# A change to a kernel

A Trainium2 kernel in Tile. Each change is traced through the code before it is run; then its result is given, and at the end why.

## The inputs

From the reference program:

~~~python
D_MODEL = 1024
BATCH = 1
SEQ = 256
DEPTH = 1
N_MEM = 256
EPS = 1e-6
GLA_HEADS = 4
GLA_DK = D_MODEL // 16
GLA_DV = D_MODEL // 8
GLA_RANK = 16
GLA_GATE_NORMALIZER = 16.0
GLA_CHUNK = 64
MOBA_HEADS = 4
MOBA_DH = D_MODEL // 16
MOBA_BLOCK = 256
MOBA_TOPK = 3
MOBA_QBLOCK = 128
MEM_HEADS = 4
MEM_DH = D_MODEL // 16
GLA_QK_W = GLA_HEADS * GLA_DK
GLA_V_W = GLA_HEADS * GLA_DV
MOBA_W = MOBA_HEADS * MOBA_DH
MEM_W = MEM_HEADS * MEM_DH
D_MIX = GLA_V_W + MOBA_W + MEM_W
IN_SPLITS = (GLA_QK_W, GLA_QK_W, GLA_V_W, GLA_V_W, GLA_RANK, MOBA_W, MOBA_W, MOBA_W, MEM_W)
D_IN = sum(IN_SPLITS)
N_GROUPS = 4
EXPERTS_PER_GROUP = 8
N_EXPERTS = N_GROUPS * EXPERTS_PER_GROUP
MOE_TOPK = 2
MOE_FF = D_MODEL // 2
MOE_BLOCK = 128
DEPTH_2 = 2
N_MIXERS = 2
N_ATTN_LAYERS = (DEPTH_2 + 1) // 2
N_SSM_LAYERS = DEPTH_2 // 2
HEAD_DIM = 64
N_HEADS = D_MODEL // (2 * HEAD_DIM)
Q_BLOCK = 128
REL_BUCKETS = 32
REL_MAX_DIST = 128
GROUP_CH = 16
GROUPS = D_MODEL // GROUP_CH
SSM_STATE = 64
def setup_inputs(seed=0):
    out = dict(first_inputs(seed))
    for name, value in second_inputs(seed + 1).items():
        if name != "x":
            out[name + "_2"] = value
    return out
def setup_inputs(seed=0):
    import zlib
    import numpy as np
    out = dict(_drawn_inputs(seed))
    spreads = {}
    factors = {'mem_norm_g': 8.0,
     'gla_out_norm_g': 22.44,
     'moba_q_norm_g': 31.181,
     'moba_k_norm_g': 27.407,
     'mem_q_norm_g': 8.0,
     'mem_k_norm_g': 8.0,
     'b_router_group': 51.615,
     'b_router_expert': 24.718,
     'ssm_lam_re_2': 200.0,
     'ssm_c_re_2': 123.528,
     'ssm_c_im_2': 124.536,
     'ssm_b_glu_2': 64.0,
     'b_gla_gk': 3.259,
     'ffn_norm_g': 7.601,
     'attn_subln_g_2': 43.768,
     'ssm_lam_im_2': 33.328,
     'ssm_log_dt_2': 37.248,
     'ssm_b_re_2': 45.736,
     'ssm_b_im_2': 45.584,
     'norm_g_2': 8.0,
     'attn_lam_2': 8.0,
     'rel_bias_2': 5.897,
     'ple_w_gate_2': 3.753}
    for name, (base, spread) in spreads.items():
        noise = np.random.default_rng([zlib.crc32(name.encode()), seed]).standard_normal(out[name].shape)
        drawn = base * np.exp(spread * noise) if base else spread * noise
        out[name] = jnp.asarray(drawn.astype(out[name].dtype))
    for name, factor in factors.items():
        out[name] = (out[name] * factor).astype(out[name].dtype)
    return out
~~~

## The kernel

This version passes the check below. Parts that the changes do not touch are left out, as marked.

~~~python
import math
from contextlib import nullcontext
import numpy as np
import concourse.bass as bass
from concourse import mybir
F32 = mybir.dt.float32
F32R = mybir.dt.float32r
BF = mybir.dt.bfloat16
I32 = mybir.dt.int32
AF = mybir.ActivationFunctionType
OP = mybir.AluOpType
AX = mybir.AxisListType
P = 128
# ... lines 14 to 16 left out
NE = 32
# ... lines 18 to 26 left out
def _units(w, nk, cols):
    k, c = w.shape
    assert c == cols
# ... lines 30 to 73 left out
def layout(i):
# ... lines 75 to 103 left out
    gu = np.empty((NE, 4, P, 2, 4, 2, P), np.float32)
    gu[..., 0, :] = g.reshape(NE, 4, 2, P, 4, P).transpose(0, 1, 3, 2, 4, 5)
    gu[..., 1, :] = u.reshape(NE, 4, 2, P, 4, P).transpose(0, 1, 3, 2, 4, 5)
    moe = np.empty((NE, 6, P, 2048), np.float32)
    moe[:, :4] = gu.reshape(NE, 4, P, 2048)
    moe[:, 4:] = d.reshape(NE, 4, P, 2, 512).transpose(0, 3, 2, 1, 4).reshape(NE, 2, P, 2048)
# ... lines 110 to 147 left out
    for l in range(2):
        ple.append(_units(i["ple_w_proj_2"][l], 2, 1024))
        wgt = i["ple_w_gate_2"][l]
        for hh in range(2):
            ple.append(_units(np.ascontiguousarray(wgt[:, 512 * hh:512 * hh + 512]), 4, 512))
# ... lines 153 to 175 left out
class Build:
# ... lines 177 to 181 left out
        V = self.nc.vector
# ... lines 183 to 199 left out
        V.scalar_tensor_tensor(t, t, RS_B, t, op0=OP.add, op1=OP.mult)
        V.scalar_tensor_tensor(w, t, RS_C, w, op0=OP.add, op1=OP.mult)
# ... lines 202 to 206 left out
        V.scalar_tensor_tensor(w, t, 1.5, w, op0=OP.add, op1=OP.mult)
        return w
    def squares(self, halves):
        ss = self.sm.tile([P, 2], F32, name="ss2", tag="ss2", bufs=4)
        for h in range(2):
            self.last = self.nc.scalar.activation(self.junk[:, 0:512], halves[h], AF.Square, accum_out=ss[:, h:h + 1])
# ... lines 213 to 234 left out
    def mm3(self, ps, act, ak, w, wk, c0, c1, first, last, pin=lambda i: i):
# ... lines 236 to 238 left out
        pin(nc.tensor.matmul(ps, hi[:, ak, :], whi[:, c0:c1], start=first, stop=False))
        pin(nc.tensor.matmul(ps, hi[:, ak, :], wlo[:, c0:c1], start=False, stop=False))
        pin(nc.tensor.matmul(ps, lo[:, ak, :], whi[:, c0:c1], start=False, stop=last))
# ... lines 242 to 281 left out
    def run(self):
        nc, tc, a = self.nc, self.tc, self.a
        from contextlib import ExitStack
        with ExitStack() as es:
# ... lines 286 to 288 left out
            self.dr = es.enter_context(tc.tile_pool(name="dr", bufs=1, space=bass.MemoryType.DRAM))
# ... lines 290 to 322 left out
    def acc(self, name="acc"):
        return self.ps.tile([P, 512], F32, name=name, tag="acc", bufs=4)
# ... lines 325 to 328 left out
    def block1(self):
# ... lines 330 to 412 left out
        def block(b):
            pss = [self.acc() if b == 1 else self.mmt() for _ in range(2)]
# ... lines 415 to 420 left out
        pss = [self.acc(), self.acc()]
# ... lines 422 to 478 left out
    def block1_out(self):
# ... lines 480 to 483 left out
        pss = [[self.acc(), self.acc()] for _ in range(2)]
        act = [[z[:, :, t * P:(t + 1) * P] for z in self.mix] for t in range(2)]
        def part(t, hh, w, k, first, last):
            self.mm3(pss[t][hh], act[t], k, w, k % 2, hh * 512, hh * 512 + 512, first, last)
        for i, k0 in ((0, 6), (1, 4)):
            w = self.split(ws[i], (2, 1024))
            for k in (k0, k0 + 1):
                for t in range(2):
                    for hh in range(2):
                        part(t, hh, w, k, k == 6, False)
# ... lines 494 to 496 left out
        for t in range(2):
# ... lines 498 to 500 left out
            for k in range(4):
                for hh in range(2):
                    part(t, hh, w[k // 2], k, False, k == 3)
            for hh in range(2):
                c = slice(hh * 512, (hh + 1) * 512)
                xs = self.x[t][:, c]
                nc.vector.tensor_tensor(xs, xs, pss[t][hh], OP.add)
                nc.scalar.activation(pss[t][hh], xs, AF.Square, accum_out=ss[:, hh:hh + 1])
                pt = self.tpt()
                for k in range(4):
                    nc.tensor.transpose(pt[:, k * P:(k + 1) * P], xs[:, k * P:(k + 1) * P], self.ident)
                nc.vector.tensor_copy(xT[:, 4 * hh:4 * hh + 4, :], pt.rearrange("p (a b) -> p a b", a=4))
                for k in range(4 * hh, 4 * hh + 4):
# ... lines 514 to 519 left out
    def prefetch(self, done, rings, eng=None, end=6 * NE):
        while len(self.units) < end:
            n = len(self.units)
            r = "a" if n >= 6 * (NE - 1) else CYCLE[n % len(CYCLE)]
# ... lines 524 to 526 left out
            if len(ring) >= size and ring[-size] >= done + (n == 6 * NE - 1):
# ... lines 528 to 562 left out
    def attn(self, kind, t, vs, dist):
        nc, b1, sm, V = self.nc, self.b1, self.sm, self.nc.vector
# ... lines 565 to 567 left out
        sp = [self.acc("s").rearrange("p (h k) -> p h k", h=2) for _ in range(2)]
# ... lines 569 to 599 left out
        po = self.acc("po")
# ... lines 601 to 612 left out
    def gla_prep(self, qk, lrT, wgk, rx):
# ... lines 614 to 629 left out
        for t in range(2):
            pc = self.acc("pc")
# ... lines 632 to 657 left out
    def gla_state(self, am, v):
        nc, b1, sm, V = self.nc, self.b1, self.sm, self.nc.vector
        mask = self.C("lt").bitcast(I32).unsqueeze(1).to_broadcast([P, 2, P])
        for t in range(2):
            ts_ = slice(t * P, (t + 1) * P)
            for m in range(2):
                r0 = 64 * m
                pa = self.acc("pa")
# ... lines 666 to 687 left out
        nc, b1, sm, V = self.nc, self.b1, self.sm, self.nc.vector
# ... lines 689 to 720 left out
    def moe(self):
        nc, mo = self.nc, self.mo
        tc, L, rs, V = self.tc, self.L, self.rs, self.nc.vector
# ... lines 724 to 773 left out
        V.memset(zero, 0.0)
        nc.tensor.matmul(pg1[:, 0:8 * CAP], zero[:, 0:P], zero, start=True, stop=False, skip_group_check=True)
        pin = tc.keep_in_program_order
        wz = mo.tile([P, 1024], BF, name="wz", tag="yhi", bufs=2)
        V.memset(wz[:, 0:512], 0.0)
        wps = self.acc("warm")
        for t in range(2):
            c = slice(32 * t, 32 * t + 32)
            pin(nc.tensor.matmul(pr[:, c], tri, ob[:, t, :], start=True, stop=t == 0))
            if t:
                pin(nc.tensor.matmul(pr[:, c], one, ob[:, 0, :], start=False, stop=True))
            self.warm(wz[:, 0:512], 2, wps, pin)
            V.scalar_tensor_tensor(pos[:, t, :], pr[:, c], 1.0, ob[:, t, :], op0=OP.add, op1=OP.mult)
            OH = one_hot(0, (t,), OH)
            for k in range(8):
                pin(nc.tensor.matmul(pg1[:, k * CAP:(k + 1) * CAP], self.x[t][:, k * P:(k + 1) * P], OH[:, t, 0, :],
                                     start=False, stop=t == 1, skip_group_check=True))
            if t == 0:
                self.warm(wz[:, 0:512], 7, wps, pin)
        nc.tensor.matmul(pr[:, 64:96], one, ob[:, 0, :], start=True, stop=False)
        nc.tensor.matmul(pr[:, 64:96], one, ob[:, 1, :], start=False, stop=True)
        def gained(dst, src, k0, n):
            V.tensor_tensor(dst, src.rearrange("p (a b) -> p a b", a=4),
                            self.p1("ffn_g")[:, k0:k0 + 4].unsqueeze(2).to_broadcast([P, 4, n]), OP.mult)
        slots, g = T("slots", [2, 32]), T("g", [2, 2])
        def slot_values():
            V.tensor_tensor(g[:, 1, :], mm[:, 1, :], mm[:, 0, :], OP.subtract)
            nc.scalar.activation(g[:, 1, :], g[:, 1, :], AF.Exp)
            V.tensor_scalar(g[:, 0, :], g[:, 1, :], 1.0, None, op0=OP.add)
            V.tensor_tensor(g[:, 0, :], g[:, 0, :], pg, OP.mult)
            V.reciprocal(g[:, 0, :], g[:, 0, :])
            V.tensor_tensor(g[:, 1, :], g[:, 1, :], g[:, 0, :], OP.mult)
            sl4 = self.C("slot4")
            psl = self.tpt("psl")
            ss = mo.tile([P, 4, P], F32, name="sl", tag="yhi", bufs=2)
            gs = mo.tile([P, 4, 2, 32], F32, name="gr", tag="yhi", bufs=2)
            for k in range(2):
                for t in range(2):
                    u, r_ = S("u", [32]), S("r_")
                    V.tensor_tensor(u, pr[:, 32 * t:32 * t + 32], oh[k][:, t, :], OP.mult)
                    V.tensor_reduce(r_, u, AX.X, OP.add)
                    s = ss[:, 2 * k + t]
                    V.tensor_scalar(s, sl4, r_, None, op0=OP.is_equal)
                    gr_ = gs[:, 2 * k + t]
                    V.tensor_scalar(gr_[:, 0, :], oh[k][:, t, :], g[:, k, t:t + 1], None, op0=OP.mult)
                    V.tensor_scalar(gr_[:, 1, :], oh[k][:, t, :], rs[t], None, op0=OP.mult)
                    nc.tensor.matmul(psl[:, 0:64], s, gr_.rearrange("p a e -> p (a e)"), start=k + t == 0, stop=k + t == 2)
            V.tensor_copy(slots, psl[:, 0:64].rearrange("p (a e) -> p a e", a=2))
        xg = mo.tile([P, 8, CAP], F32, name="xg1", tag="ylo", bufs=2)
        for h in range(2):
            gained(xg[:, 4 * h:4 * h + 4, :], pg1[:, 128 * h:128 * h + 128], 4 * h, CAP)
        def gather_steps(oh_of, n, x):
            xg = mo.tile([P, 8, n], F32, name="xg", tag="ylo" if n == CAP else "xg",
                         bufs=2 if n == CAP else 1)
            xt = []
            for half in range(2):
                c = slice(half * 512, half * 512 + 512)
                pt = self.tpt("pgx")
                for t in range(2):
                    nc.tensor.matmul(pt[:n, :], oh_of(t), x[t][:, c], start=t == 0, stop=t == 1)
                xt.append(mo.tile([P, 512], F32, name="xt", tag="yhi", bufs=2))
                if half == 0:
                    nc.scalar.activation(xt[half][:n, :], pt[:n, :], AF.Copy)
                else:
                    V.tensor_copy(xt[half][:n, :], pt[:n, :])
                yield
            for half in range(2):
                pt = self.tpt("pgx")
                for k in range(4):
                    nc.tensor.transpose(pt[:, k * n:(k + 1) * n], xt[half][:n, k * P:(k + 1) * P], self.ident[:n, :n])
                gained(xg[:, 4 * half:4 * half + 4, :], pt[:, 0:4 * n], 4 * half, n)
                yield xg
        def gather(oh_of, n, x):
            for xg in gather_steps(oh_of, n, x):
                pass
            return xg
        def expert(units, xg, s0, ohT, cols, acc, behind=None, mid=None):
            up = self.mmt("up")
            for k in range(8):
                u = units(k // 2).rearrange("p (k j c) -> p k j c", k=2, j=4)
# ... lines 854 to 859 stand in the diff
            hid = sg
            V.scalar_tensor_tensor(hid, up[:, P:256], rcol, sg, op0=OP.mult, op1=OP.mult)
            if behind:
                behind(hid)
            if mid:
                next(mid)
            pt = self.tpt("hidT")
            nc.tensor.transpose(pt[:, 0:P], hid, self.ident)
            hT = mo.tile([P, P], F32, name="hidT", tag="slk", bufs=2)
            V.tensor_copy(hT, pt[:, 0:P])
            if mid:
                next(mid)
            oT = ohT()
            ys = []
            for hh in range(2):
                pd = self.mmt("pd")
                if mid:
                    next(mid)
                u = units(4 + hh).rearrange("p (k c) -> p k c", k=4)
                for j in range(4):
                    nc.tensor.matmul(pd[32 * j:32 * j + 32, :], hT[:, 32 * j:32 * j + 32], u[:, j, :],
                                     start=True, stop=True, skip_group_check=True)
                yhi = mo.tile([P, 512], F32R, name="yhi", tag="yhi", bufs=2)
# ... lines 883 to 896 stand in the diff
                nc.tensor.matmul(po[:, t * P:(t + 1) * P], posb[:, t, e:e + 1].to_broadcast([P, P]), self.identb,
                                 start=True, stop=True)
            oT = mo.tile([P, 256], F32R, name="oT", tag="oT", bufs=1)
            V.tensor_scalar(oT, po[:, 0:256], self.C("slotp"), None, op0=OP.is_equal)
            return oT
        posb = T("posb", [2, 32], BF)
        V.tensor_copy(posb, pos)
        cmax = T("cmax", [1])
        V.tensor_reduce(cmax, pr[:, 64:96], AX.X, OP.max)
        cnt = T("cnt", [32])
        V.tensor_copy(cnt, pr[:, 64:96])
# ... lines 908 to 913 stand in the diff
                for p in self.rstack[::-1]:
                    p.__exit__(None, None, None)
                self.hlB = self.pool("hlB", HL, "right")
                self.hl = self.hlB.__enter__()
            s0 = CAP * (e % 4)
            if e not in (check, check + 1):
                self.prefetch(6 * e, RINGS, None, 6 * check + 13 if e < check else 6 * NE)
            def cols():
                if e == 0:
                    slot_values()
                return slots[:, 1, e:e + 1], slots[:, 0, e:e + 1]
            def behind(hid):
                mark = mo.tile([P, 1], F32, name="mark")
                with tc.issue_after(nc.gpsimd.tensor_copy(mark, hid[:, 0:1]).ins):
                    self.prefetch(6 * e, RINGS, nc.gpsimd)
            def mid():
                for xg_ in gather_steps(lambda t: OH[:, t].rearrange("p e s -> p (e s)"), P, self.x):
                    xgs.append(xg_)
                    yield
            xgs = []
            expert(lambda i: self.units[6 * e + i], xg, s0,
                   lambda: main_ohT(e), cols, lambda t, h: (macc[t][h], e == 0, e == NE - 1),
                   behind if e == check + 1 else None, mid() if e == 0 else None)
            if e == 0:
                xg = xgs[-1]
            elif e % 4 == 3 and e < NE - 1:
                OH = one_hot(e // 4 + 1)
                xg = gather(lambda t: OH[:, t].rearrange("p e s -> p (e s)"), P, self.x)
            if e == check:
                rv = nc.values_load(cnti[0:1, 0:1], min_val=0, max_val=256)
                with tc.If(rv > CAP):
                    self.overflow(cnt, cmax, pos, oh, g, gather, expert)
        for hh in range(2):
            for t in range(2):
                xs = self.x[t][:, hh * 512:(hh + 1) * 512]
                V.tensor_tensor(xs, xs, macc[t][hh], OP.add)
    def overflow(self, cnt, cmax, pos, oh, g, gather, expert):
        nc, tc, a, mo, V = self.nc, self.tc, self.a, self.mo, self.nc.vector
        nr = 256 // CAP
        flag = mo.tile([P, nr, NE], I32, name="flag", tag="OH", bufs=1)
        for r in range(nr):
            V.tensor_scalar(flag[:, r, :], cnt, float(CAP * r) + 0.5, None, op0=OP.is_gt)
        nrt = mo.tile([P, 1], F32, name="nrt")
        nri = mo.tile([P, 1], I32, name="nri")
        V.memset(nrt, 0.0)
        for r in range(nr):
            V.scalar_tensor_tensor(nrt, cmax, float(CAP * r) + 0.5, nrt, op0=OP.is_gt, op1=OP.add)
        V.tensor_copy(nri, nrt)
        Ga = mo.tile([P, 2, NE + 1], F32, name="Ga")
        for t in range(2):
            V.tensor_scalar(Ga[:, t, 0:NE], oh[0][:, t, :], g[:, 0, t:t + 1], None, op0=OP.mult)
            V.scalar_tensor_tensor(Ga[:, t, 0:NE], oh[1][:, t, :], g[:, 1, t:t + 1], Ga[:, t, 0:NE],
                                   op0=OP.mult, op1=OP.add)
            V.tensor_copy(Ga[:, t, NE:NE + 1], self.rs[t])
        xs = self.dr.tile([P, 2048], F32, name="xsave")
        for t in range(2):
            nc.sync.dma_start(xs[:, t * D:(t + 1) * D], self.x[t])
        ec = mo.tile([P, 1], F32, name="ec")
        rc = mo.tile([P, 1], F32, name="rc")
        V.memset(rc, 0.0)
        flat = flag.rearrange("p r e -> p (r e)")
        rounds = nc.values_load(nri[0:1, 0:1], min_val=0, max_val=nr)
        with tc.For_i(1, rounds, 1) as r:
            V.tensor_scalar(rc, rc, float(CAP), None, op0=OP.add)
            V.memset(ec, -1.0)
            with tc.For_i(0, NE, 1) as e:
                V.tensor_scalar(ec, ec, 1.0, None, op0=OP.add)
                fl = nc.values_load(flat[0:1, bass.ds(r * NE + e, 1)], min_val=0, max_val=1)
                with tc.If(fl > 0):
                    sel = mo.tile([P, NE], F32, name="osel")
                    V.tensor_scalar(sel, self.C("w32"), ec, float(-NE), op0=OP.add, op1=OP.add)
                    V.tensor_scalar(sel, sel, 0.0, None, op0=OP.is_equal)
                    ohr, q = [], mo.tile([P, NE], F32, name="oq")
                    pgs = self.mmt("opgs")
                    po = self.tpt("ooh")
                    for t in range(2):
                        pe = mo.tile([P, 1], F32, name=f"ope{t}")
                        V.tensor_tensor(q, sel, pos[:, t, :], OP.mult)
                        V.tensor_reduce(pe, q, AX.X, OP.add)
                        V.tensor_scalar(pe, pe, rc, -1.0, op0=OP.subtract, op1=OP.add)
                        of = mo.tile([P, P], F32, name="ohf", tag="slk", bufs=2)
                        V.tensor_scalar(of, self.C("slot4"), pe, None, op0=OP.is_equal)
                        nc.tensor.matmul(pgs[:, 0:NE + 1], of, Ga[:, t, :], start=t == 0, stop=t == 1)
                        nc.tensor.transpose(po[:, t * P:(t + 1) * P], of, self.ident)
                        ohr.append(of)
                    gcol = mo.tile([P, 1], F32, name="ogc")
                    rcol = mo.tile([P, 1], F32, name="orc")
                    V.tensor_tensor(q, sel, pgs[:, 0:NE], OP.mult)
                    V.tensor_reduce(gcol, q, AX.X, OP.add)
                    V.tensor_copy(rcol, pgs[:, NE:NE + 1])
                    oT = mo.tile([P, 256], F32R, name="ooT", tag="oT", bufs=1)
                    V.tensor_copy(oT, po[:, 0:256])
                    xo = self.load(xs)
                    xg = gather(lambda t: ohr[t][:, 0:CAP], CAP, [xo[:, t * D:(t + 1) * D] for t in range(2)])
                    units = [self.load(a["moe"][bass.ds(e, 1), i].rearrange("o p c -> (o p) c")) for i in range(6)]
                    expert(units.__getitem__, xg, 0, lambda: oT, lambda: (rcol, gcol),
                           lambda t, hh: ((self.mmt if t else self.tpt)("oacc"), True, True))
    att_v, att_qk = (0, 6), (2, 4, 8, 10)
    def block2(self):
        nc, tc, wk = self.nc, self.tc, self.wk
        o2 = self.off["p2"]
        n2 = max(e for _, e in o2.values())
        prm = wk.tile([P, n2], F32, name="prm2")
        nc.gpsimd.dma_start(prm, self.a["p2"])
        def p2(n):
# ... lines 1019 to 1047 left out
    def add_normed(self, t, halves, grow, half=0, last=False):
        nc, tc = self.nc, self.tc
        with self.tc.issue_after(self.last.ins) if t == 1 else nullcontext():
# ... lines 1051 to 1057 left out
        for h in range(2):
            with tc.issue_after(r_) if h and not last else nullcontext():
                w = gained(1) if h else w0
            xs = self.x[t][:, h * 512:h * 512 + 512]
            r_ = nc.vector.scalar_tensor_tensor(xs, w, r, xs, op0=OP.mult, op1=OP.add).ins
            if last:
                nc.sync.dma_start(self.out[t * P:(t + 1) * P, h * 512:h * 512 + 512], xs)
        if not last:
# ... lines 1066 to 1072 left out
    def ffn(self, f, l, n0, hook=None):
# ... lines 1074 to 1082 left out
        acc = [[self.acc() for _ in range(2)] for _ in range(2)]
# ... lines 1084 to 1106 left out
        def out_(j, t):
            if (j, t) not in hid:
                transposed()
            for k in range(2):
                for hh in range(2):
                    self.mm3(acc[t][hh], hid[j, t], k, wout[j], k, hh * 512, hh * 512 + 512,
# ... lines 1113 to 1132 left out
        for j in range(2, NB):
# ... lines 1134 to 1137 left out
            for t in range(2):
                in_(j, t)
                out_(j - 1, t)
                if j == NB - 1:
# ... lines 1142 to 1144 left out
                    self.add_normed(t, acc[t], grow, 1)
            if hook:
                next(hook, None)
    def diff_attn(self):
        nc, wk, a, sm, tc = self.nc, self.wk, self.a, self.sm, self.tc
        V = nc.vector
# ... lines 1151 to 1171 left out
        with self.pool("att") as at:
            oT = [self.act_tiles("oT") for _ in range(2)]
# ... lines 1174 to 1199 left out
            def unit(g, t, t5):
# ... lines 1201 to 1203 left out
                sp = [self.acc("s").rearrange("p (h k) -> p h k", h=2) for _ in range(2)]
# ... lines 1205 to 1223 left out
                pT = self.acc("pT").rearrange("p (h k) -> p h k", h=2)
                sT = at.tile([P, 2, 256], F32, name="sT", tag="sT", bufs=2)
                po = self.acc("po")
# ... lines 1227 to 1248 left out
                self.hilo(oT[t][0][:, 2 * g:2 * g + 2, :], oT[t][1][:, 2 * g:2 * g + 2, :],
# ... lines 1250 to 1269 left out
            for t in range(2):
                acc = [self.mmt() if t == 0 else self.acc() for _ in range(2)]
                for h in range(8):
                    if t == 1 and h == 4:
                        self.ahead()
                    for hh in range(2):
                        self.mm3(acc[hh], oT[t], h, wo, h, hh * 512, hh * 512 + 512, h == 0, h == 7)
                self.add_normed(t, acc, grow)
    def ple_proj(self, l, tiles, ps, pin=lambda i: i):
# ... lines 1279 to 1284 left out
        for t in range(2):
            act = [z[:, :, t * P:(t + 1) * P] for z in (phi, plo)]
            pj.append([])
            for hh in range(2):
                pj[t].append(ps(t))
                for k in range(2):
                    self.mm3(pj[t][hh], act, k, wp, k, hh * 512, hh * 512 + 512, k == 0, k == 1, pin)
        return pj
    def ple(self, l, pj=None):
        nc, a, tc = self.nc, self.a, self.tc
        with tc.tile_pool(name=f"ple{l}", bufs=1) as pp:
            if pj is None:
                pj = self.ple_proj(l, [pp.tile([P, 2, 256], dt_, name=n)
                                       for n, dt_ in (("pT", F32), ("phi", F32R), ("plo", F32R))],
                                   lambda t: self.acc())
# ... lines 1300 to 1302 left out
            for t in range(2):
                for hh in range(2):
                    ps = self.mmt()
                    if t == 1 and hh == 1:
                        self.ahead()
                    sg = self.tmp()
                    n = 256 if (l, t, hh) == (1, 1, 1) else 512
                    for c in (slice(c0, c0 + n) for c0 in range(0, 512, n)):
                        if c.start:
                            ps = self.mmt()
                        for k in range(8):
                            self.mm3(ps[:, c], act[t], k, w[2 * hh + k // 4], k % 4, c.start, c.stop, k == 0, k == 7)
                        nc.scalar.activation(sg[:, c], ps[:, c], AF.Sigmoid, scale=rs[t])
                        p = pj[t][hh][:, c]
# ... lines 1317 to 1319 left out
        V = self.nc.vector
# ... lines 1321 to 1324 left out
        V.tensor_scalar(n, r, 1.4426950408889634, 12582912.0, op0=OP.mult, op1=OP.add)
# ... lines 1326 to 1329 left out
        V.tensor_scalar(q, r, co[8], co[7], op0=OP.mult, op1=OP.add)
# ... lines 1331 to 1334 left out
        V.tensor_scalar(r.bitcast(I32), n, 8388608.0, None, op0=OP.mult)
# ... lines 1336 to 1338 left out
        V = nc.vector
# ... lines 1340 to 1374 left out
        def cmul(dr, di, xr, xi, yr, yi, u, w, V=V):
# ... lines 1376 to 1407 left out
        V.tensor_scalar(WI, WI, sgn, None, op0=OP.mult)
# ... lines 1409 to 1450 left out
    def s5_mats(self):
        nc, a, sp = self.nc, self.a, self.sp
        V = nc.vector
# ... lines 1454 to 1467 left out
        def first(gq):
# ... lines 1469 to 1515 left out
        for gq in range(17):
            cur = first(gq) if gq < 16 else None
# ... lines 1518 to 1521 left out
    def s5(self):
        nc, tc, a, wk = self.nc, self.tc, self.a, self.wk
        V = nc.vector
        with tc.tile_pool(name="ssm", bufs=1) as sp:
# ... lines 1526 to 1588 left out
            for q in range(4):
                po[q] = self.acc("yT")
# ... lines 1591 to 1593 left out
            def out(q, lhs, m, last):
                for k in range(4):
                    for j in range(4):
                        i = 4 * k + j
                        pin(nc.tensor.matmul(po[q][32 * j:32 * j + 32, k * P:(k + 1) * P], lhs(k, j),
                                             m[k // 2][:, i % 8 * P:(i % 8 + 1) * P], start=False, stop=last,
# ... lines 1600 to 1653 left out
            def transposed(hf):
                for tq in range(2):
                    pt = self.acc("yt")
# ... lines 1657 to 1676 left out
            for q in range(4):
# ... lines 1678 to 1684 left out
                if q == 1:
# ... lines 1686 to 1690 left out
                    first = [self.split_half(*w0[i], 512, pin) for i in range(2)]
                if q == 2:
                    first.append(self.split_half(*w0[2], 512, pin))
            first.append(self.split_half(*w0[3], 512, pin))
            w0 = [c for h in first for c in h]
            ps0 = [self.mmt() for _ in range(2)]
            def some(ks, passes, first=False, last=False):
                for t in range(2):
                    todo = [(k, p) for k in ks for p in passes]
                    for k, (x, y) in todo:
                        pin(nc.tensor.matmul(ps0[t], act[t][x][:, k, :], w0[k][y], start=first and (k, (x, y)) == todo[0],
                                             stop=last and (k, (x, y)) == todo[-1]))
            with_hi, with_lo = [(0, 0), (1, 0)], [(0, 1)]
            some((0, 2), with_hi, first=True)
# ... lines 1705 to 1707 left out
            some((1, 3, 5, 7), with_hi + with_lo, last=True)
# ... lines 1709 to 1760 left out
~~~

## The check

Each version is built for the chip and then run in the instruction-level simulator with its race detector on. The run must end, and the outputs must be finite and agree with the reference within bounds. A version can fail by a data race, a semaphore race, a deadlock, NaN or inf, wrong values, a read of memory that it has not written, or a refusal by the build. The simulator fills memory that was never written with NaN and refuses most reads of bytes that still belong to an earlier tile. Tile gives a tile its slot at its first write; tiles of one tag take their slots in the order in which the code first writes them, while other ready work may be reordered; a deadlock over slots is found when the kernel is built.

## Change 1, to the kernel above

~~~diff
--- before.py
+++ after.py
@@ -854,6 +854,9 @@
                 for j in range(4):
                     nc.tensor.matmul(up[32 * j:32 * j + 32, 0:256], xg[:, k, s0:s0 + CAP], u[:, k % 2, j, :],
                                      start=k == 0, stop=k == 7, skip_group_check=True)
+            if self.late:
+                self.late()
+                self.late = None
             rcol, gcol = cols()
             sg = mo.tile([P, P], F32, name="sg", tag="slk", bufs=2)
             nc.scalar.activation(sg, up[:, 0:P], AF.Silu, scale=rcol)
@@ -883,14 +886,19 @@
                 ylo = mo.tile([P, 512], F32R, name="ylo", tag="ylo", bufs=2)
                 self.hilo(yhi, ylo, pd, gcol)
                 ys.append((yhi, ylo))
-            for hh in range(2):
-                for t in range(2):
-                    o, first, last = acc(t, hh)
-                    nc.tensor.matmul(o, oT[:, t * P:(t + 1) * P], ys[hh][0], start=first, stop=False)
-                    nc.tensor.matmul(o, oT[:, t * P:(t + 1) * P], ys[hh][1], start=False, stop=last)
-                    if first and last:
-                        xs = self.x[t][:, hh * 512:(hh + 1) * 512]
-                        V.tensor_tensor(xs, xs, o, OP.add)
+            def add():
+                for hh in range(2):
+                    for t in range(2):
+                        o, first, last = acc(t, hh)
+                        nc.tensor.matmul(o, oT[:, t * P:(t + 1) * P], ys[hh][0], start=first, stop=False)
+                        nc.tensor.matmul(o, oT[:, t * P:(t + 1) * P], ys[hh][1], start=False, stop=last)
+                        if first and last:
+                            xs = self.x[t][:, hh * 512:(hh + 1) * 512]
+                            V.tensor_tensor(xs, xs, o, OP.add)
+            if mid:
+                self.late = add
+            else:
+                add()
         def main_ohT(e):
             po = self.tpt("ohT")
             for t in range(2):
@@ -908,6 +916,7 @@
         cnti = T("cnti", [1], I32)
         V.tensor_copy(cnti, cmax)
         macc = [[self.acc(f"macc{t}{h}") for h in range(2)] for t in range(2)]
+        self.late = None
         check = 27
         for e in range(NE):
             if e == NE - 1:
~~~

### Trace

1. Hunks in order.
 - Hunk 1: after expert's `up` matmuls, `self.late()` runs if set, and is then cleared. It touches whatever the stored function touches.
 - Hunk 2: the output loop becomes a nested `add()`. With `mid` it is stored in `self.late`, otherwise it is called at once. Its matmuls touch PSUM `o` from `acc(t, hh)`, SBUF `oT` (tag `oT`, bufs 1), and `ys` (tags `yhi` and `ylo`, bufs 2 each).
 - Hunk 3: `self.late = None` before the expert loop.

2. Who sets and reads `self.late`? Hunk 3 sets it before `for e in range(NE)`, so the first test in expert 0 finds None. Only e = 0 passes `mid() if e == 0 else None`. A generator object is truthy, so expert 0 stores `add` and the other 31 call it directly. Expert 1 runs the stored function after its `up` matmuls and clears it. The experts called from `overflow` come at e = 27 and find None. No attribute is read before it is set.

3. Do the delayed operands keep their slots? `pg1[:, 128 * h:128 * h + 128]` rearranged with a=4 gives CAP = 32.
 - In expert 0, `mid` takes four steps: two make `xt` (tag `yhi`), and two transpose them. The third step runs before yhi of hh=0 and consumes xt[0]. The fourth runs before yhi of hh=1 and consumes xt[1]. The two `yhi` slots can therefore pass to ys[0][0] and ys[1][0].
 - The gather has n = P = 128, so its `xg` has tag "xg", not `ylo`. The initial `xg1` is in `ylo`; expert 0's `up` matmuls read it before the second ylo needs a slot.
 - Between expert 0's end and the late call, the printed lines first write `up` and prefetched units. They write no `yhi`, `ylo` or `oT` tile. Expert 1's own `oT = ohT()` comes after the late call, so it waits for the late matmuls' reads. No cycle is seen through these three tags.

4. Does TensorE order place the delayed products before expert 1's products? In expert 1 the code order is `up` matmuls, late `add`, transpose of hid, `pd`, then its own `add`. Expert 0's eight matmuls into the four `macc` tiles still come first among the writes to them. The Trainium skill on TensorE says matmuls start and complete in program order, and the code order on one accumulator gives the dependency. The sequence of contributions is right; the flags remain to be traced.

5. What values does `add()` get for `first` and `last`? The call is `o, first, last = acc(t, hh)`, now evaluated when `add` runs. The argument is `lambda t, h: (macc[t][h], e == 0, e == NE - 1)`. This lambda takes `e` from the enclosing `moe` scope, where `for e in range(NE)` rebinds it; it has no default argument that fixes `e`. Python looks up the variable at the call.
 - First trip, e = 0: expert 0 computes `oT` and `ys`, stores `add`, and returns without calling `acc`.
 - Second trip, e = 1: expert 1 runs `self.late()`, so `acc(0, 0)` returns `(macc[0][0], False, False)`. The first matmul gets `start=False`. The other three accumulators get the same. Expert 1's own `add` then also has `e == 0` False.
 - Middle trip, e = 15: `(macc, False, False)`.
 - Last trip, e = 31: `(macc, False, True)`.
 No matmul into any `macc` tile therefore has `start=True`. `oT` does not share this fault: `main_ohT(e)` is called inside expert 0 while e is still 0.

6. Is anything else clearing those banks? `macc = [[self.acc(f"macc{t}{h}") ...` only names the tiles, and `acc` is `self.ps.tile([P, 512], F32, name=name, tag="acc", bufs=4)`. Each tile is one 2 KiB bank, and the four take all four slots of the tag. No memset or zero matmul on `macc` is printed. The zero matmul with `start=True` goes to `pg1`, another tile, and clears the bits of its own bank only. Part of moe's opening is left out, but `macc` is created after it.

7. What do the banks hold? Tag "acc" was used earlier by block 1's accumulators and by `wps = self.acc("warm")`, which the warm matmuls use; its `wz` operand is zero. For instance `pss = [[self.acc(), self.acc()] for _ in range(2)]` in block1_out wrote full 512-column results, and afterwards `nc.scalar.activation(pss[t][hh], xs, AF.Square, ...)` put squares of x there. By the Trainium skill on PSUM, a matmul without the first flag adds where the written bit is set and overwrites where it is clear. ScalarE writes do not clear bits. Full-width matmuls left the bits set on all 512 columns of the four quadrants, unless a later start in that bank cleared some. The first late matmul into such a bank therefore reads the old word and adds to it.

8. Could this come out harmless? A bank whose old content is all zero, as warm's may be, would. Only one such tile is visible against four accumulators, and none of the others is shown to be zeroed. Numerically, squares or partial sums of earlier tiles would be added to x by `V.tensor_tensor(xs, xs, macc[t][hh], OP.add)`. Before that point, though, the accumulating matmul reads bytes that a finished tile wrote and that the new `macc` tile has never written. The check refuses that kind of read, so it comes ahead of a comparison of values.

9. Remaining places. `if first and last` stays False for the main experts, as before. In `overflow` the lambda gives `True, True` and `add()` runs at once, so that path is unchanged. The operand types and memories of the moved matmuls are unchanged: `oT` and `ys` in SBUF, output in PSUM. Space does not grow, as no tile is added.

10. Weighing. The late-bound `e` is certain on every schedule: four accumulation groups open without the flag that clears the written bits, on banks that earlier "acc" tiles wrote. The forecast is a refused read of another tile's data, at the first late matmul in expert 1. If the simulator did not treat accumulation as such a read, wrong values would follow. A builder's check of groups opened without a start is a further possibility; the printed lines do not settle it. The slot and order questions raise no fault that would come earlier.

Verdict before the run: it reads memory that it has not written, or goes out of bounds (chance of passing: 3 in 100).

### Result

The version read memory that it had not written, or went out of bounds.

~~~text
RuntimeError: Attempt to read data for psum tensor macc00_1629 (id: 78) accessed memory that's potentially conflicting with
  - acc_1267 (line 324, 
~~~

## Trying a fix

Step 5 found this fault: the stored `add` calls `acc` when `e` is already 1, so no `start=True` reaches `macc`. The message names `macc00_1629`, the first accumulator that `add` writes, and the earlier tile `acc_1267` from line 324, the allocation in `acc`. The flags must be those of expert 0.

~~~diff
--- before.py
+++ after.py
@@ -942,5 +942,5 @@
             xgs = []
             expert(lambda i: self.units[6 * e + i], xg, s0,
-                   lambda: main_ohT(e), cols, lambda t, h: (macc[t][h], e == 0, e == NE - 1),
+                   lambda: main_ohT(e), cols, lambda t, h, e=e: (macc[t][h], e == 0, e == NE - 1),
                    behind if e == check + 1 else None, mid() if e == 0 else None)
             if e == 0:
~~~

The default `e=e` fixes the expert number when the lambda is made, so the stored `add` opens all four `macc` groups with `start=True`, and expert 31 still closes them. Calls `acc(t, hh)` pass two arguments, so the default stands. No tile or space is added. What remains is the slot order: `oT`, `yhi` and `ylo` live until expert 1's late call, while its prefetch and `up` need none of them. A hidden deadlock through the unit ring is the small risk. Chance of passing: 90 in 100.

The patched version passed the check.

The pass confirms that expert 0's flags were the fault and that the delayed `add` then builds without a slot deadlock; the patched version was not run on a chip. The patch cures the fault: the four groups open with `start=True` again. It gives up nothing of the change and adds no ordering. `lambda: main_ohT(e)` also reads `e` late, but it is called within its own trip and needs no mend.

## Why change 1 failed

A closure reads its loop variable when it is called; that is how Python binds names. The check's description supplies the other rule: most reads of bytes that still belong to an earlier tile are refused. A matmul with `start=False` can add to such bytes, and the message shows that the simulator counts this as a read. Before the change the output loop ran inside `expert`, while `e` was still 0, so the first products had `start=True`.

A chip could give wrong values too: by the Trainium skill on PSUM, a matmul without the first flag adds where the written bit is set and overwrites where it is clear. No start clears the `macc` banks, so sums depend on bits left by earlier matmuls; where they are set, old words are added to the result (not run).

The trace in hindsight. The forecast was right. Step 5 decided it, and steps 6 and 8 carried it to the refused read. Step 6 noted that part of `moe`'s opening is left out; step 7's choice of which earlier "acc" tile lay underneath was only an example, and the message does not say which call of `acc` made the tile it names. The result settles step 10's doubt: the refusal comes at the read, before any comparison of values, and no builder check stopped it earlier. Steps 3 and 4, on slots and order, are supported by the pass of the patched version.

To carry over. When a call is moved out of the loop trip that made its closure, list each loop variable the closure reads and evaluate it at the new call time. Check above all the one that sets a matmul's `start`.
